# A change to a kernel

A Trainium2 kernel in raw Bass. Each change is traced through the code before it is run; then its result is given, and at the end why.

## The inputs

From the reference program:

~~~python
D_MODEL = 1024
BATCH = 1
SEQ = 256
DEPTH = 2
PLE_DIM = 256
EPS = 1e-6
CHUNK = 64
ROPE_THETA = 10000.0
RET_HEADS = 4
RET_DK = 128
RET_DV = 256
RET_QK = RET_HEADS * RET_DK
RET_V = RET_HEADS * RET_DV
GDN_HEADS = 8
GDN_DK = 128
GDN_DV = 128
GDN_QK = GDN_HEADS * GDN_DK
GDN_V = GDN_HEADS * GDN_DV
GDN_CONV_DIM = 2 * GDN_QK + GDN_V
CONV_WIDTH = 4
D_FF = 2816
N_EXPERTS = 8
TOP_K = 2
D_FF_EXPERT = 1408
N_DENSE = (DEPTH + 1) // 2
N_MOE = DEPTH // 2
OFF_RQ = RET_QK
OFF_RK = OFF_RQ + RET_QK
OFF_RV = OFF_RK + RET_V
OFF_RG = OFF_RV + RET_V
OFF_GQKV = OFF_RG + GDN_CONV_DIM
OFF_GZ = OFF_GQKV + GDN_V
OFF_GA = OFF_GZ + GDN_HEADS
OFF_GB = OFF_GA + GDN_HEADS
OFF_MG_RET = OFF_GB + D_MODEL
D_IN = OFF_MG_RET + D_MODEL
SPLIT_IDX = (OFF_RQ, OFF_RK, OFF_RV, OFF_RG, OFF_GQKV, OFF_GZ, OFF_GA, OFF_GB, OFF_MG_RET)
N_MIXERS = 2
N_A_LAYERS = (DEPTH + 1) // 2
N_B_LAYERS = DEPTH // 2
HG_EXPAND = 128
HG_HEADS = D_MODEL // HG_EXPAND
HG_KDIM = HG_EXPAND
HG_CHUNK = 32
def setup_inputs(seed=0):
    out = dict(first_inputs(seed))
    for name, value in second_inputs(seed + 1).items():
        if name != "x":
            out[name + "_2"] = value
    return out
def setup_inputs(seed=0):
    import zlib
    import numpy as np
    out = dict(_drawn_inputs(seed))
    spreads = {}
    factors = {'norm_ple': 8.0}
    for name, (base, spread) in spreads.items():
        noise = np.random.default_rng([zlib.crc32(name.encode()), seed]).standard_normal(out[name].shape)
        drawn = base * np.exp(spread * noise) if base else spread * noise
        out[name] = jnp.asarray(drawn.astype(out[name].dtype))
    for name, factor in factors.items():
        out[name] = (out[name] * factor).astype(out[name].dtype)
    return out
~~~

## The kernel

This version passes the check below. Parts that the changes do not touch are left out, as marked.

~~~python
from contextlib import ExitStack
import numpy as np
import concourse.bass as bass
from concourse import mybir
F32 = mybir.dt.float32
U32 = mybir.dt.uint32
I32 = mybir.dt.int32
ALU = mybir.AluOpType
ACT = mybir.ActivationFunctionType
AX = mybir.AxisListType.X
P = 128
T = 256
TT = T // P
D = 1024
KT = D // P
DEPTH = 2
# ... lines 17 to 28 left out
R = 6
SLOT = 2048
NEG = -1.0e30
def shape_constants():
    i = np.arange(P)
    f = np.float32
    up = (i[:, None] <= i[None, :]).astype(f)
    sup = (i[:, None] < i[None, :]).astype(f)
    one = np.ones((P, P), f)
    c = {"ident": np.eye(P, dtype=f),
         "mI": np.concatenate([up, one, up], 1), "mS": np.concatenate([sup, one, sup], 1)}
    lg = np.log1p(-np.exp2(-5.0 - np.arange(RET_H)))
    for h in range(RET_H):
        rel = i[None, :] - i[:, None]
        dg = np.where(rel >= 0, np.exp(np.maximum(rel, 0) * lg[h]), 0.0)
        off = np.exp((rel + P) * lg[h])
        c[f"ret{h}"] = (np.concatenate([dg, off, dg], 1) * P ** -0.5).astype(f)
    for n in range(7):
        b = 1 << n
        same = (i[:, None] // (2 * b)) == (i[None, :] // (2 * b))
        c[f"mg{n}"] = (same & ((i[:, None] // b) % 2 == 0) & ((i[None, :] // b) % 2 == 1)).astype(f)
    for n, d in enumerate(DIL):
        diff = i[:, None] - i[None, :]
        dg = (diff >= 0) & (diff % d == 0)
        off = (diff % d == 0) & (((diff + P) // d <= P))
# ... lines 54 to 72 stand in the diff
    return c
def cols(v):
    return v.reshape(-1, P).T
def host_layout(x):
    consts = shape_constants()
    b = {n: consts.pop(n) for n in ("ident", "mI", "mhalf", "eps")}
# ... lines 79 to 81 left out
    b["first"] = np.zeros((P, 0), np.float32)
    b.update(consts)
    for l in range(DEPTH):
# ... lines 85 to 89 left out
        b[f"conv{l}"] = x["conv_w"][l].reshape(4, 24, P).transpose(2, 1, 0).reshape(P, 96)
        b[f"alog{l}"] = np.broadcast_to(x["a_log"][l][None, :], (P, GH))
        b[f"dtb{l}"] = np.broadcast_to(x["dt_bias"][l][None, :], (P, GH))
        b[f"wab{l}"] = x["w_in"][l][:, OFF_GA:OFF_MR].reshape(KT, P, 16).transpose(1, 0, 2).reshape(P, P)
        b[f"pT{l}"] = x["p"][l, 0].T.reshape(2, P, T).transpose(1, 0, 2).reshape(P, 2 * T)
# ... lines 95 to 97 left out
    b["router"] = x["router"][0].reshape(KT, P, EXPERTS).transpose(1, 0, 2).reshape(P, KT * EXPERTS)
# ... lines 99 to 101 left out
def build(nc, columns, ins, out, unit_freed):
    ctx = ExitStack()
    with ctx:
# ... lines 105 to 113 left out
        h = sb("h", [P, KT, T])
        xn = sb("xn", [P, TT, D])
        uT = sb("uT", [P, KT, T])
# ... lines 117 to 119 left out
        def col(name, a=0, b=None):
            o, w = columns[name]
            return small[:, o + a:o + (w if b is None else b)]
# ... lines 123 to 125 left out
        ident, ones = col("ident"), col("mI", P, T)
        triu = col("mI", 0, P)
        triu_ones = col("mI", 0, T)
        eps, mhalf = col("eps"), col("mhalf")
# ... lines 130 to 148 left out
        psum_full = sem("psum_full")
# ... lines 150 to 155 left out
        rope_in, rope_cos, rope_out = sem("rope_in"), sem("rope_cos"), sem("rope_out")
# ... lines 157 to 192 left out
        def slab_list():
            def wide(name, w, k0, n, c0, c):
                slabs.append((name, w[k0:k0 + n * P, c0:c0 + c].rearrange("(k p) c -> p k c", p=P), n, c))
            def linear(name, w, c0, width, kt=KT):
# ... lines 197 to 201 left out
            for l in range(DEPTH):
# ... lines 203 to 211 left out
                linear(f"mggdn{l}", w, OFF_MG, D)
                linear(f"brgdn{l}", ins["w_br_gdn"][l], 0, D)
                linear(f"wo{l}", ins["w_out"][l], 0, D)
                ffn(f"ffn{l}", DENSE_E if l % 2 == 0 else EXPERTS)
                wide(f"ple{l}", ins["w_ple"][l], 0, 2, 0, D)
                linear(f"plg{l}", ins["w_ple_gate"][l], 0, D)
            for l in range(DEPTH):
                if l % 2 == 0:
                    w = ins["hgrn_w_in_2"][0]
                    linear("hq", w, 0, D)
                    linear("hf", w, D, D)
                    linear("hv", w, 2 * D, D)
                    linear("hgt", w, 3 * D, D)
                    linear("ho", ins["hgrn_w_out_2"][0], 0, D)
                else:
                    w = ins["attn_w_in_2"][0]
                    for g in range(3):
                        for j in range(3):
                            linear(f"at{g}{j}", w, (3 * g + j) * D, D)
                    linear("ao", ins["attn_w_out_2"][0], 0, D)
                ffn(f"sffn{l}", DENSE_E)
        slab_list()
        def ffn_weights(name):
# ... lines 235 to 237 left out
            elif name == "ffn1":
# ... lines 239 to 270 left out
        def tick(s_, by=1):
            ticks[id(s_)] = ticks.get(id(s_), 0) + by
            last[0] = (s_, ticks[id(s_)])
            if s_ is psum_full:
                full_at[current[0]] = last[0]
            return s_
        def take_unit(pe, name, slot=None):
            if slot is None:
                slot = next_slot[0] % ring_pairs[0]
                next_slot[0] = slot + 1
            slot_of[name], pair_before[name] = slot, holds.get(slot)
            holds[slot] = current[0] = name
            if pair_before[name] in freed:
                k_, v_ = freed[pair_before[name]]
                pe.wait_ge(by_name[k_], v_)
            return ps[slot]
        def filled(name):
            full_at[name] = last[0]
        def full(eng, name):
            eng.wait_ge(*full_at[name])
            return ps[slot_of[name]]
        def free(name):
            freed_now[name] = (name_of[id(last[0][0])], last[0][1])
# ... lines 294 to 314 left out
        def linear_t(pe, slab, unit, src=uT, first=None, early=False):
            acc = take_unit(pe, unit)
            for half in range(2):
                w = take_slab(pe, slab)
                for m in range(4):
                    mm = linear_t_tile(pe, acc, w, half, m, src, first if m == 0 else None)
                    if early and half == 1 and m == 1:
                        mm.then_inc(tick(psum_full), 1)
# ... lines 323 to 325 left out
        def linear_t_tile(pe, acc, w, half, m, src, first=None):
# ... lines 327 to 333 left out
        def linear_n(pe, slab, unit, src=uT, halves=2):
            acc = take_unit(pe, unit)
# ... lines 336 to 349 left out
        def u_wait(pe, name, k):
            if name in MOD_BEFORE:
                pe.wait_ge(u_shift, KT * list(MOD_BEFORE).index(name) + k + 1)
            else:
                pe.wait_ge(u_ready, KT * U_ORDER.index(name) + k + 1)
# ... lines 355 to 357 left out
        def sq_dve(dve, name, i):
            n, sqb = S_ORDER.index(name), squares(name)
            dve.wait_ge(sq_done, 4 * n + i + 1)
            if i == 0:
                dstep(dve, dve.tensor_tensor(half_sum, flat8(sqb)[:, 0:2 * T], flat8(sqb)[:, 2 * T:4 * T], ALU.add))
                dstep(dve, dve.tensor_tensor(sq_acc, half_sum[:, 0:T], half_sum[:, T:2 * T], ALU.add))
            elif i == 1:
                dstep(dve, dve.tensor_tensor(sq_acc, sq_acc, sqb[:, 4, :], ALU.add))
                dstep(dve, dve.tensor_tensor(sq_acc, sq_acc, sqb[:, 5, :], ALU.add))
            else:
                dve.tensor_tensor(sq_acc, sq_acc, sqb[:, 6, :], ALU.add).then_inc(tick(sq_sum), 1)
        def stat_pe(pe, name):
            n, sqb = S_ORDER.index(name), squares(name)
            acc = take_unit(pe, f"st{name}")
# ... lines 372 to 379 left out
            mm.then_inc(tick(psum_full), 1)
            acc = take_unit(pe, f"rb{name}")
            pe.wait_ge(diag_done, n + 1)
            pe.matmul(acc[:, 0:T], ones, rdiag, start=True, stop=True).then_inc(tick(psum_full), 1)
        def stat_dve(dve, name):
            n = S_ORDER.index(name)
            dve.tensor_scalar(msq, full(dve, f"st{name}")[:, 0:2], 1.0 / D, EPS, ALU.mult, ALU.add).then_inc(tick(ms_done), 1)
# ... lines 387 to 396 left out
        def turn_pe(pe, name, src):
            pe.wait_ge(nat_ready, T_ORDER.index(name) + 1)
            for half in range(2):
                acc = take_unit(pe, f"t{half}{name}")
# ... lines 401 to 404 left out
                mm.then_inc(tick(psum_full), 1)
        def turn_dve(dve, name, dst, gain, shift=None, same=False):
            unit = f"t0{name}"
            acc = full(dve, unit)
            for k in range(4):
                g = gain[:, 0:1] if same else gain[:, k:k + 1]
                if shift is None:
                    i_ = dve.tensor_scalar(dst[:, k, :], acc[:, k * T:(k + 1) * T], g, None, ALU.mult)
                else:
                    i_ = dve.tensor_scalar(dst[:, k, :], acc[:, k * T:(k + 1) * T], g, shift[:, k:k + 1], ALU.mult, ALU.add)
            i_.then_inc(tick(t_ready_lo), 1)
            free(unit)
        def turn_act(act, name, dst, gain, shift=None, same=False):
            unit = f"t1{name}"
            acc = full(act, unit)
            for k in range(4):
                g = gain[:, 0:1] if same else gain[:, 4 + k:5 + k]
                b = 0.0 if shift is None else shift[:, 4 + k:5 + k]
                i_ = act.activation(dst[:, 4 + k, :], acc[:, k * T:(k + 1) * T], ACT.Identity, bias=b, scale=g)
# ... lines 424 to 435 left out
        def shift_act(act, name, shift):
# ... lines 437 to 439 left out
            for k in range(KT):
                act.wait_ge(u_mul, KT * list(MOD_BEFORE).index(name) + k + 1)
                act.activation(uT[:, k, :], uT[:, k, :], ACT.Identity, bias=shift[:, k:k + 1]).then_inc(tick(u_shift), 1)
        def norm_dve(dve, name, gain, shift=None):
            rb = stat_dve(dve, name)
            for k in range(KT):
                i_ = dve.scalar_tensor_tensor(uT[:, k, :], h[:, k, :], gain[:, k:k + 1], rb, ALU.mult, ALU.mult)
                i_.then_inc(tick(u_ready if shift is None else u_mul), 1)
            free(f"rb{name}")
        H_BEFORE = {"ffn0": 1, "ple0": 2, "mix1": 3, "ffn1": 4, "ple1": 5, "final": 6,
                    "smix0": 7, "sffn0": 8, "smix1": 9, "sffn1": 10}
# ... lines 451 to 463 stand in the diff
                act.wait_ge(rope_out, n - 1)
            i_ = act.activation(rope_x[n % 2], acc[:, :], ACT.Copy)
            i_.then_inc(tick(rope_in), 1)
            free(unit)
        def rope_pool(pool, n, dst, cos):
# ... lines 469 to 484 stand in the diff
        o_ret = area(4, 2048).rearrange("p (t d) -> p t d", t=TT)
        o_gdn = area(6, 2048).rearrange("p (t d) -> p t d", t=TT)
        cv = area(8, 6144).rearrange("p (k t) -> p k t", t=T)
        vb = area(14, 2048).rearrange("p (t d) -> p t d", t=TT)
        oT = xn.rearrange("p t d -> p (t d)").rearrange("p (k t) -> p k t", t=T)
        s_ret = [area(16 + k * 0.375, 384) for k in range(2)]
# ... lines 491 to 510 left out
        gbeta = small_tile(32).rearrange("p (n c) -> p n c", c=4)
        RET_ORDER = ["s0", "s1", "o0", "s2", "o1", "s3", "o2", "o3"]
        def mixer_pe(pe, l):
            stat_pe(pe, f"mix{l}")
            for j in range(2):
                linear_t(pe, f"rqk{l}", f"rqk{l}{j}", first=None if j else f"mix{l}")
            if l == 0:
# ... lines 518 to 524 stand in the diff
            pe.wait_ge(ret_v, 2 * l + 2)
            for what in RET_ORDER:
                n = int(what[1])
                acc = take_unit(pe, f"ret{what}{l}")
                if what[0] == "s":
                    q, k = (qk_ret[:, (4 * a + n) * T:(4 * a + n + 1) * T] for a in range(2))
                    pe.matmul(acc[:, 0:T], k[:, 0:P], q, start=True, stop=True)
# ... lines 532 to 539 left out
                mm.then_inc(tick(psum_full), 1)
                if what == "o1":
                    linear_t(pe, f"gqkv{l}", f"gqkv{l}0")
            for j in range(6):
                if j:
                    linear_t(pe, f"gqkv{l}", f"gqkv{l}{j}")
                if j < 2:
                    continue
                pe.wait_ge(sq_out, 4 * l + j - 1)
                acc = take_unit(pe, f"nrm{l}{j - 2}")
# ... lines 550 to 552 left out
                mm.then_inc(tick(psum_full), 1)
            acc = take_unit(pe, f"ab{l}")
            wab = col(f"wab{l}").rearrange("p (k c) -> p k c", c=16)
            for t in range(TT):
                for k in range(KT):
                    mm = pe.matmul(acc[:, t * 16:(t + 1) * 16], uT[:, k, t * P:(t + 1) * P], wab[:, k, :],
                                   start=(k == 0), stop=(k == KT - 1))
            mm.then_inc(tick(psum_full), 1)
# ... lines 561 to 563 left out
            for t in range(TT):
                acc = take_unit(pe, f"v{l}{t}")
                for n in range(GH):
                    mm = pe.transpose(acc[:, n * P:(n + 1) * P], cv[:, 16 + n, t * P:(t + 1) * P], ident)
                mm.then_inc(tick(psum_full), 1)
            pe.wait_ge(g_ready, l + 1)
            acc = take_unit(pe, f"gc{l}")
# ... lines 571 to 574 left out
            mm.then_inc(tick(psum_full), 1)
# ... lines 576 to 590 left out
        def beside_pe(pe, l, i):
# ... lines 592 to 598 left out
            if i % 8 == 0:
                take_unit(pe, unit, 3)
# ... lines 601 to 606 left out
        def solve_pe(pe, l, half):
            def spread(n):
                i = l * GH + n
                pe.wait_ge(ab_bc, i + 1)
                acc = take_unit(pe, f"sp{l}{n}")
# ... lines 612 to 615 left out
                pe.matmul(acc[:, 640:768], b[:, 3, :], ident, start=True, stop=True).then_inc(tick(psum_full), 1)
            def gram(n):
                i = l * GH + n
                pe.wait_ge(kb_out, i + 1)
                acc = take_unit(pe, f"gr{l}{n}")
# ... lines 621 to 624 left out
                pe.matmul(acc[:, 768:896], k[:, P:T], q[:, P:T], start=True, stop=True).then_inc(tick(psum_full), 1)
# ... lines 626 to 639 left out
            acc = take_unit(pe, f"x0{l}{half}")
            for i in range(8):
                mm = pe.transpose(acc[:, i * P:(i + 1) * P], XT[:, i, :], ident)
            mm.then_inc(tick(psum_full), 1)
            for lev in range(1, 7):
                pe.wait_ge(c_out, 7 * s + lev + 1)
                pe.wait_ge(x_out, 13 * s + 2 * lev)
                acc = take_unit(pe, f"m{lev}{l}{half}")
                for i in range(8):
                    mm = pe.matmul(acc[:, i * P:(i + 1) * P], CT[:, i, :], X[:, i, :], start=True, stop=True)
                mm.then_inc(tick(psum_full), 1)
                beside_pe(pe, l, 24 * half + 10 + 2 * lev)
                pe.wait_ge(m_out, 6 * s + lev)
                if lev < 6:
                    acc = take_unit(pe, f"p{lev}{l}{half}")
                    for i in range(8):
                        mm = pe.matmul(acc[:, i * P:(i + 1) * P], XT[:, i, :], MS[:, i, :], start=True, stop=True)
                    mm.then_inc(tick(psum_full), 1)
                acc = take_unit(pe, f"q{lev}{l}{half}")
                for i in range(8):
                    mm = pe.matmul(acc[:, i * P:(i + 1) * P], MS[:, i, :], XT[:, i, :], start=True, stop=True)
                mm.then_inc(tick(psum_full), 1)
                beside_pe(pe, l, 24 * half + 11 + 2 * lev)
            pe.wait_ge(x_out, 13 * s + 13)
            acc = take_unit(pe, f"u1{l}{half}")
# ... lines 665 to 667 left out
            mm.then_inc(tick(psum_full), 1)
            pe.wait_ge(u_out, 2 * s + 1)
            acc = take_unit(pe, f"r{l}{half}")
            for i in range(HALF):
                mm = pe.matmul(acc[:, i * P:(i + 1) * P], AT[:, i, P:T], U1[:, i * P:(i + 1) * P], start=True, stop=True)
            mm.then_inc(tick(psum_full), 1)
            pe.wait_ge(r_out, s + 1)
            acc = take_unit(pe, f"u2{l}{half}")
# ... lines 676 to 678 left out
            mm.then_inc(tick(psum_full), 1)
            pe.wait_ge(u_out, 2 * s + 2)
            acc = take_unit(pe, f"o{l}{half}")
# ... lines 682 to 687 left out
            mm.then_inc(tick(psum_full), 1)
        def mixer_act(act, l):
# ... lines 690 to 704 left out
            for j in range(6):
# ... lines 706 to 710 left out
                if j == 0:
                    act.wait_ge(rope_out, 2 * l + 2)
# ... lines 713 to 716 left out
                w = col(f"conv{l}")
# ... lines 718 to 728 left out
            act.activation(nea, col(f"alog{l}"), ACT.Exp).then_inc(tick(ab_abs), 1)
# ... lines 730 to 740 left out
            turn_act(act, f"oret{l}", oT, col(f"ret_gn{l}"))
# ... lines 742 to 763 left out
            turn_act(act, f"ogdn{l}", oT, col(f"gdn_gn{l}"), same=True)
# ... lines 765 to 786 left out
            free(unit)
            act.activation(root, root, ACT.Exp, scale=-0.5).then_inc(tick(nrm_root), 1)
        def mixer_dve(dve, l):
            if l == 0:
                for i in range(3):
                    sq_dve(dve, "mix0", i)
            norm_dve(dve, f"mix{l}", col(f"norm_mix{l}"))
# ... lines 794 to 800 stand in the diff
                acc = full(dve, unit)
                if what[0] == "s":
                    i_ = dve.tensor_tensor(s_ret[n % 2], acc[:, 0:384], col(f"ret{n}"), ALU.mult)
                    i_.then_inc(tick(ret_s), 1)
                    free(unit)
                    continue
                for t in range(TT):
# ... lines 808 to 812 left out
                for t in range(TT):
                    i_ = dve.tensor_scalar(brs[:, t:t + 1], bag[:, 2 * t + 1:2 * t + 2], EPS, None, ALU.add)
# ... lines 815 to 835 left out
            for j in range(6):
# ... lines 837 to 840 left out
                w = col(f"conv{l}")
                for tap in (2, 1, 0):
                    for a in range(4):
                        c = (4 * j + a) * 4 + tap
                        i_ = dve.scalar_tensor_tensor(cacc[j % 2][:, a, :], cin[j % 2][:, a, tap:tap + T], w[:, c:c + 1],
                                                      cacc[j % 2][:, a, :], ALU.mult, ALU.add)
# ... lines 847 to 853 left out
            dve.tensor_tensor(g2(gx), ga, col(f"dtb{l}").unsqueeze(1).broadcast_to([P, TT, GH]), ALU.add).then_inc(tick(ab_x), 1)
# ... lines 855 to 857 left out
            i_ = dve.scalar_tensor_tensor(gx, gx, 0.0, gab, ALU.max, ALU.add)
            dstep(dve, i_)
            free(f"ab{l}")
            i_ = dve.scalar_tensor_tensor(gbeta[:, :, 0:2].rearrange("p c t -> p t c"), g2(gx), -1.0,
                                     nea.unsqueeze(1).broadcast_to([P, TT, GH]), ALU.mult, ALU.mult)
            i_.then_inc(tick(g_ready), 1)
            dve.wait_ge(g_ready, l + 1)
            for t in range(TT):
                unit = f"v{l}{t}"
                acc = full(dve, unit)
                i_ = dve.tensor_tensor(vb[:, t, :].rearrange("p (n c) -> p n c", c=P), acc[:, :].rearrange("p (n c) -> p n c", c=P),
                                       gbeta[:, :, 2 + t].unsqueeze(2).broadcast_to([P, GH, P]), ALU.mult)
# ... lines 870 to 875 left out
            turn_dve(dve, f"oret{l}", oT, col(f"ret_gn{l}"))
            for half in range(2):
                solve_dve(dve, l, half)
            turn_dve(dve, f"ogdn{l}", oT, col(f"gdn_gn{l}"), same=True)
# ... lines 880 to 882 left out
        def merge_dve(dve, l, br, j):
# ... lines 884 to 894 left out
            else:
                dstep(dve, dve.tensor_tensor(btmp, acc[:, :], gate, ALU.mult))
                free(unit)
                dve.tensor_tensor(m, m, btmp, ALU.add).then_inc(tick(merged_out), 1)
        def add_h(dve, units, following):
            for i, (a, b) in enumerate(PARTS):
# ... lines 901 to 907 left out
                dve.tensor_tensor(hh, hh, acc[:, (a % 4) * T:(a % 4 + b - a) * T], ALU.add).then_inc(tick(h_new), 1)
# ... lines 909 to 913 left out
        def solve_dve(dve, l, half):
# ... lines 915 to 937 left out
            idb = ident.unsqueeze(1).broadcast_to([P, 8, P])
# ... lines 939 to 970 left out
        def head_norm_dve(dve, n, unit, gated, hsqr):
            dve.wait_ge(hn_sq, n + 1)
            dstep(dve, dve.tensor_reduce(hsum[:, 0:8], hsqr.rearrange("p (n c) -> p n c", c=P), AX, ALU.add))
            dve.tensor_scalar(hms[:, 0:8], hsum[:, 0:8], 1.0 / P, EPS, ALU.mult, ALU.add).then_inc(tick(hn_ms), 1)
            dve.wait_ge(hn_rs, n + 1)
            acc = full(dve, unit)
            i_ = dve.tensor_tensor(hsqr.rearrange("p (n c) -> p n c", c=P), acc[:, :].rearrange("p (n c) -> p n c", c=P),
                                   hrs[:, 0:8].unsqueeze(2).broadcast_to([P, 8, P]), ALU.mult)
# ... lines 979 to 985 left out
        def mixer_pool(pool, l):
# ... lines 987 to 989 left out
            for j in range(2):
                rope_pool(pool, 2 * l + j, qk_ret[:, j * 1024:(j + 1) * 1024], col("cos1"))
# ... lines 992 to 995 left out
            for half in range(2):
                s = 2 * l + half
                h0 = half * HALF
                def spread(n):
                    if l * GH + n >= 2:
                        pool.wait_ge(kb_out, l * GH + n - 1)
                    pool.tensor_copy(bc[n % 2], gbeta[:, n, :].unsqueeze(2).broadcast_to([P, 4, P])).then_inc(tick(ab_bc), 1)
                spread(h0)
                for n in range(h0, h0 + HALF):
# ... lines 1005 to 1010 left out
                    pool.tensor_tensor(decI[n % 2], dec[n % 2], col("mI"), ALU.mult).then_inc(tick(dec_mask), 1)
                    pool.tensor_tensor(decS[n % 2], dec[n % 2], col("mS"), ALU.mult).then_inc(tick(dec_mask), 1)
                pool.wait_ge(a_out, 2 * (l * GH + h0 + HALF))
                for lev in range(7):
# ... lines 1015 to 1018 left out
                    m = col(f"mg{lev}").unsqueeze(1).broadcast_to([P, HALF, P])
# ... lines 1020 to 1028 left out
        ADA_C = 6 * D // EXPERTS
        ADA_E = DEPTH * KT // 2
# ... lines 1031 to 1033 left out
        ada_part = [area(9, 6 * D), area(18, 6 * D)]
# ... lines 1035 to 1042 left out
        def ffn_pe(pe, name):
# ... lines 1044 to 1047 left out
            if name == "ffn1":
                u_wait(pe, name, KT - 1)
                acc = take_unit(pe, "router")
                wr = col("router").rearrange("p (k c) -> p k c", c=EXPERTS)
                for t in range(TT):
                    for k in range(KT):
                        mm = pe.matmul(acc[:, t * 8:(t + 1) * 8], uT[:, k, t * P:(t + 1) * P], wr[:, k, :],
                                       start=(k == 0), stop=(k == KT - 1))
                mm.then_inc(tick(psum_full), 1)
                pe.wait_ge(gate_b, 1)
                for q in range(2):
                    acc = take_unit(pe, f"gate{q}")
# ... lines 1060 to 1063 left out
                    mm.then_inc(tick(psum_full), 1)
            bank = [take_unit(pe, f"{name}{w}") for w in ("gate", "up", "y0", "y1")]
# ... lines 1066 to 1069 left out
            with pe.Fori(0, e_count) as e:
# ... lines 1071 to 1093 left out
                def down(g):
# ... lines 1095 to 1097 left out
                    for t0 in range(0, GROUPS[g], 2):
                        k_n = min(2, GROUPS[g] - t0)
                        w = slab(D, k_n)
# ... lines 1101 to 1144 left out
        def ffn_dve(dve, name, gain, shift=None):
# ... lines 1146 to 1161 left out
            with dve.Fori(0, e_count) as e:
                for g in range(3):
# ... lines 1164 to 1167 left out
                    if name == "ffn1":
                        dve.tensor_tensor(raw[:, 0:n], sil[:, 0:n], bank[1][:, 0:n], ALU.mult).then_inc(tick(hid_raw), 1)
                        dve.wait_ge(hid_raw, e * 3 + (g + 1))
                        dve.tensor_tensor(hg, raw[:, 0:n].rearrange("p (a t) -> p a t", t=T),
                                          gateb[:, bass.ds(e, 1), :].broadcast_to([P, GROUPS[g], T]), ALU.mult).then_inc(tick(hid_out), 1)
# ... lines 1173 to 1206 left out
        def ffn_pool(pool, name):
            stat_pool(pool, name)
            if name == "ffn1":
                pool.wait_ge(rt_l, 1)
                pool.tensor_copy(gbc, gates.unsqueeze(2).broadcast_to([P, 16, P])).then_inc(tick(gate_b), 1)
        plb = area(0, 2048)
        plg = area(16, 2048).rearrange("p (k t) -> p k t", t=T)
        def ple_pe(pe, l):
            w = take_slab(pe, f"ple{l}")
            pT = col(f"pT{l}").rearrange("p (k t) -> p k t", t=T)
            for j in range(2):
# ... lines 1218 to 1222 left out
                mm.then_inc(tick(slab_used if j else psum_full), 1)
# ... lines 1224 to 1254 left out
        def ple_dve(dve, l):
# ... lines 1256 to 1260 left out
            for i, (a, b) in enumerate(PARTS):
# ... lines 1262 to 1264 left out
                dve.tensor_tensor(flat8(h)[:, c], flat8(h)[:, c], flat8(plg)[:, c], ALU.add).then_inc(tick(h_new), 1)
# ... lines 1266 to 1278 left out
        def ada_slabs():
            return [(l, a) for a in range(KT // 2) for l in range(DEPTH)]
# ... lines 1281 to 1283 left out
        def ada_sum_dve(dve, e, i):
# ... lines 1285 to 1287 left out
            for k in range(2):
# ... lines 1289 to 1293 left out
                else:
                    i_ = dve.scalar_tensor_tensor(part, w, x, part, ALU.mult, ALU.add)
                i_.then_inc(tick(ada_sum), 1)
        def ada_pe(pe):
            pe.wait_ge(ada_sum, ADA_FREE + 2 * ADA_E * EXPERTS)
            acc = take_unit(pe, "ada")
            for l in range(DEPTH):
                for c in range(6 * KT):
                    mm = pe.matmul(acc[:, l * 6 * KT + c:l * 6 * KT + c + 1], ada_part[l][:, c * P:(c + 1) * P],
                                   ones[:, 0:1], start=True, stop=True)
            mm.then_inc(tick(psum_full), 1)
        def ada_bias_dve(dve):
            acc = full(dve, "ada")
            for l in range(DEPTH):
                i_ = dve.tensor_tensor(col(f"adab{l}"), col(f"adab{l}"), acc[:, l * 6 * KT:(l + 1) * 6 * KT], ALU.add)
            dstep(dve, i_)
            free("ada")
        def ada_dve(dve, l):
            dstep(dve, dve.tensor_copy(mod, col(f"adab{l}")))
            for dst, c, g in ((gmix, 8, 0), (grow, 16, 1), (gmix2, 32, 2), (grow2, 40, 3)):
                i_ = dve.scalar_tensor_tensor(dst, mod[:, c:c + 8], 1.0, col(f"ng{l}{g}"), ALU.add, ALU.mult)
# ... lines 1315 to 1342 left out
        def post_dve(dve, name, following):
# ... lines 1344 to 1347 left out
            for i, (a, b) in enumerate(PARTS):
                c = slice(a * T, b * T)
                dve.wait_ge(y_out, base + i + 1)
                i_ = dve.tensor_tensor(yg[:, a:b, :], yg[:, a:b, :], rb.unsqueeze(1).broadcast_to([P, b - a, T]), ALU.mult)
# ... lines 1352 to 1354 left out
                dve.tensor_tensor(flat8(h)[:, c], flat8(h)[:, c], flat8(yg)[:, c], ALU.add).then_inc(tick(h_new), 1)
# ... lines 1356 to 1373 left out
        def hgrn_pe(pe):
# ... lines 1375 to 1384 left out
            for t in range(TT):
                acc = take_unit(pe, f"kn{t}")
                for n in range(GH):
                    mm = pe.transpose(acc[:, n * P:(n + 1) * P], ke[:, n, t * P:(t + 1) * P], ident)
                mm.then_inc(tick(psum_full), 1)
            for t in range(TT):
                acc = take_unit(pe, f"ha{t}")
# ... lines 1392 to 1394 left out
                mm.then_inc(tick(psum_full), 1)
            pe.wait_ge(hg_nat, 2)
            pe.wait_ge(hg_v, 2)
            def grow_state(c):
                t, r = c // 4, HG_C * (c % 4)
                acc_u = take_unit(pe, f"hu{c}")
# ... lines 1401 to 1403 left out
                mm.then_inc(tick(psum_full), 1)
            for t in range(TT):
                pe.wait_ge(hg_a, t + 1)
                acc = take_unit(pe, f"ho{t}")
# ... lines 1408 to 1410 left out
                for c in range(4 * t, 4 * t + 4):
                    r = HG_C * (c % 4)
                    if c:
# ... lines 1414 to 1418 left out
                        if c % 4 == 3:
                            current[0] = f"ho{t}"
                            mm.then_inc(tick(psum_full), 1)
                    if c % 4 < 3:
                        grow_state(c)
                    elif c < NC - 1:
# ... lines 1425 to 1431 left out
        def hgrn_act(act):
# ... lines 1433 to 1453 left out
            for unit, dst, f_ in (("hv0", hv, ACT.Copy), ("hv1", hv, ACT.Copy), ("hgt0", hg, ACT.Silu), ("hgt1", hg, ACT.Silu)):
                j = int(unit[-1])
                act.activation(dst[:, :, j * 512:(j + 1) * 512], full(act, unit)[:, :].rearrange("p (t c) -> p t c", t=TT), f_).then_inc(tick(hg_v if f_ == ACT.Copy else hg_gt), 1)
# ... lines 1457 to 1465 left out
            turn_act(act, "so0", oT, col("hgng"))
            post_act(act, "spost0", ["wo0", "wo1"], grow)
        def hgrn_dve(dve):
# ... lines 1469 to 1473 left out
            dstep(dve, dve.tensor_scalar(oml, lbs, -1.0, 1.0, ALU.mult, ALU.add))
            flat = lambda x, j: x[:, 4 * j:4 * j + 4, :].rearrange("p a t -> p (a t)")
            dve.memset(aT.rearrange("p t n c -> p (t n c)"), 0.0)
            for j in range(2):
                dve.wait_ge(hg_f, 2 * j + 2)
                for n in range(4 * j, 4 * j + 4):
                    dve.tensor_scalar(hf[:, n, :], hf[:, n, :], oml[:, n:n + 1], lbs[:, n:n + 1], ALU.mult, ALU.add)
                    i_ = dve.tensor_scalar(hk[:, n, :], hk[:, n, :], oml[:, n:n + 1], None, ALU.mult)
                i_.then_inc(tick(hg_ff), 1)
            for j in range(2):
                dve.wait_ge(hg_ln, j + 1)
                for n in range(4 * j, 4 * j + 4):
                    i_ = dve.tensor_tensor_scan(hb[:, n, :], col("reset"), hf[:, n, :], 0.0, ALU.mult, ALU.add)
# ... lines 1487 to 1489 left out
                dve.tensor_tensor(ke[:, 4 * j:4 * j + 4, :].rearrange("p n (c s) -> p (n c) s", s=HG_C),
                                  bj[:, :, HG_C - 1:HG_C].broadcast_to([P, 4 * NC, HG_C]), bj, ALU.subtract).then_inc(tick(hg_b), 1)
# ... lines 1492 to 1500 left out
            for t in range(TT):
                unit = f"ha{t}"
                acc = full(dve, unit)
                m = col("hg").bitcast(U32).unsqueeze(1).broadcast_to([P, GH, P])
                dve.copy_predicated(aT[:, t], m, acc[:, :].rearrange("p (n c) -> p n c", c=P)).then_inc(tick(hg_a), 1)
                free(unit)
            def state(c):
# ... lines 1508 to 1515 left out
                dstep(dve, dve.tensor_tensor(s_tmp, S[c % 2], lasts[:, :, c:c + 1].broadcast_to([P, GH, P]), ALU.mult))
                dve.tensor_tensor(S[(c + 1) % 2], s_tmp, v, ALU.add).then_inc(tick(hg_s), 1)
# ... lines 1518 to 1527 left out
            turn_dve(dve, "so0", oT, col("hgng"))
            post_dve(dve, "spost0", "sffn0")
        PAIRS = GH // 2
        cos2, sin2 = area(24, T), area(24.25, T)
# ... lines 1532 to 1541 left out
        def attention_order():
            lin = []
            for g in range(3):
                chunks = [("lin", g, j) for j in range(6)]
                seq = [chunks[0]]
                for j in range(1, 5):
                    seq += [chunks[j], ("rope", g, j - 1)]
# ... lines 1549 to 1561 left out
        ROPE0 = 2 * DEPTH
        def chunk_dst(g, j):
            return (aq, aq, ak, ak)[j][g][:, 4 * (j % 2):4 * (j % 2) + 4, :].rearrange("p a t -> p (a t)")
        def attn_pe(pe):
            stat_pe(pe, "smix1")
            for what, g, j in AT_SEQ:
                i = g * PAIRS + j
                if what == "lin":
                    if j < 4:
                        linear_t(pe, f"at{g}{j // 2}", f"al{g}{j}", first="smix1" if g == 0 and j == 0 else None)
# ... lines 1572 to 1578 stand in the diff
                    for n in range(2):
                        q, k = aq[g][:, 2 * j + n, :], ak[g][:, 2 * j + n, :]
                        pe.matmul(acc[:, n * 512:n * 512 + P], q[:, 0:P], k[:, 0:P], start=True, stop=True)
                        mm = pe.matmul(acc[:, n * 512 + P:n * 512 + 384], q[:, P:T], k, start=True, stop=True)
                    mm.then_inc(tick(psum_full), 1)
                elif what == "t":
                    pe.wait_ge(at_p, i + 1)
                    acc = take_unit(pe, f"aw{g}{j}")
# ... lines 1587 to 1589 left out
                    mm.then_inc(tick(psum_full), 1)
                else:
                    pe.wait_ge(at_t, i + 1)
                    pe.wait_ge(at_v, 2 * g + 2)
                    acc = take_unit(pe, f"ao{g}{j}")
# ... lines 1595 to 1601 left out
                    mm.then_inc(tick(psum_full), 1)
# ... lines 1603 to 1608 left out
        def attn_act(act):
# ... lines 1610 to 1612 left out
            act.activation(sin2, sin2, ACT.Sin).then_inc(tick(tab_sin), 1)
            act.activation(cos2, cos2, ACT.Sin).then_inc(tick(rope_tab), 1)
            for what, g, j in AT_SEQ:
                i = g * PAIRS + j
                if what == "lin":
                    if j < 4:
                        rope_act(act, ROPE0 + 4 * g + j, f"al{g}{j}")
# ... lines 1620 to 1625 left out
                elif what == "s":
# ... lines 1627 to 1633 left out
                elif what == "t":
# ... lines 1635 to 1645 left out
        C3 = 2 * np.pi - C1 - C2
        PI_IN = 3.1415925
        def attn_dve(dve):
# ... lines 1649 to 1651 left out
            dstep(dve, dve.tensor_scalar(ang, ang, col("freq2"), None, ALU.mult))
            dstep(dve, dve.tensor_scalar(kf, ang, 1.0 / (2 * np.pi), 12582912.0, ALU.mult, ALU.add))
            dstep(dve, dve.tensor_scalar(kf, kf, 12582912.0, None, ALU.subtract))
            for c in (C1, C2, C3):
                dstep(dve, dve.scalar_tensor_tensor(ang, kf, -c, ang, ALU.mult, ALU.add))
            dstep(dve, dve.tensor_scalar(sin2, ang, PI_IN, -PI_IN, ALU.min, ALU.max))
            dstep(dve, dve.tensor_scalar(cos2, sin2, float(np.pi / 2), None, ALU.add))
            dstep(dve, dve.tensor_scalar(kf, cos2, float(np.pi), -2 * np.pi, ALU.is_gt, ALU.mult))
            dstep(dve, dve.tensor_tensor(cos2, cos2, kf, ALU.add))
            dve.tensor_scalar(cos2, cos2, PI_IN, -PI_IN, ALU.min, ALU.max).then_inc(tick(at_part), 1)
            dve.wait_ge(rope_tab, 1)
# ... lines 1663 to 1669 stand in the diff
                    if g * PAIRS + j >= 2:
                        dve.wait_ge(at_t, g * PAIRS + j - 1)
                    v = ss[j % 2]
                    m = col(f"at{g}").unsqueeze(1).broadcast_to([P, 2, 384])
                    i_ = dve.scalar_tensor_tensor(v, acc[:, :].rearrange("p (n c) -> p n c", n=2)[:, :, 0:384], P ** -0.5, m, ALU.mult, ALU.add)
                    dstep(dve, i_)
# ... lines 1676 to 1680 left out
                elif what == "o":
# ... lines 1682 to 1687 left out
                    dst = ao[g][:, :, j * 256:(j + 1) * 256].rearrange("p t (n c) -> p t n c", c=P)
                    dve.tensor_tensor(dst, src, w4(rz[:, c:c + 4]).broadcast_to([P, TT, 2, P]), ALU.mult).then_inc(tick(at_o), 1)
# ... lines 1690 to 1695 left out
            dve.tensor_tensor(g3(wg), g3(lse), mx3.unsqueeze(1).broadcast_to([P, 3, 16]), ALU.subtract).then_inc(tick(at_part), 1)
            dve.wait_ge(at_lse, 2)
            dstep(dve, dve.tensor_tensor(wsum, wg[:, 0:16], wg[:, 16:32], ALU.add))
            dstep(dve, dve.tensor_tensor(wsum, wsum, wg[:, 32:48], ALU.add))
            dstep(dve, dve.reciprocal(wsum, wsum))
            dstep(dve, dve.tensor_tensor(g3(wg), g3(wg), wsum.unsqueeze(1).broadcast_to([P, 3, 16]), ALU.mult))
            for g in range(3):
                o = ao[g].rearrange("p t (n c) -> p t n c", c=P)
                i_ = dve.tensor_tensor(o, o, w4(wg[:, g * 16:(g + 1) * 16]).broadcast_to([P, TT, GH, P]), ALU.mult)
            dstep(dve, i_)
            dstep(dve, dve.tensor_tensor(ao[0], ao[0], ao[1], ALU.add))
            dve.tensor_tensor(ao[0], ao[0], ao[2], ALU.add).then_inc(tick(nat_ready), 1)
# ... lines 1708 to 1729 left out
        def _(act):
# ... lines 1731 to 1744 left out
            act.activation(cond, col("cond"), ACT.Silu).then_inc(tick(cond_out), 1)
# ... lines 1746 to 1749 left out
        def _(dve):
            def stages():
                for l in range(DEPTH):
                    yield lambda: mixer_dve(dve, l)
                    yield lambda: ffn_dve(dve, f"ffn{l}", col(f"norm_ffn{l}"))
# ... lines 1755 to 1764 left out
            dve.tensor_tensor(lbs, col("hglb"), col("hglb"), ALU.subtract).then_inc(tick(hg_lb), 1)
            run(stages())
        @block.gpsimd
        def _(pool):
# ... lines 1769 to 1781 left out
            def attn_pool(pool):
                stat_pool(pool, "smix1")
                pool.wait_ge(rope_tab, 1)
                for what, g, j in AT_SEQ:
                    if what == "rope":
                        if g == 2 and j % 2 == 0:
                            pool.wait_ge(at_s, PAIRS)
                        rope_pool(pool, ROPE0 + 4 * g + j, chunk_dst(g, j), cos2)
# ... lines 1790 to 1793 left out
        def _(sp):
            sp.dma_start(flat8(h), ins["x"]).then_inc(x_in, 16)
            n = 0
            for name, src, kt, c in slabs[:slab_n[0]]:
                if src is not None:
                    if n >= R:
                        sp.wait_ge(slab_used, n - R + 1)
                    dst = ring[:, n % R, 0:kt * c].rearrange("p (k c) -> p k c", c=c)
                    sp.dma_start(dst, src).then_inc(slab_in[n % R], 16)
                    n += 1
                    continue
                gate, up, down = ffn_weights(name)
                with sp.Fori(0, kt) as e:
                    for j, (what, a, b) in enumerate(ffn_slabs()):
                        sp.wait_ge(slab_used, e * PER_E + (n + j - R + 1))
                        slot = (n + j) % R
                        if what == "d":
                            dst = ring[:, slot, 0:b * D].rearrange("p (k c) -> p k c", c=D)
                            src = down(e, a * P, b * P).rearrange("a (k p) c -> p (a k) c", p=P)
                        else:
                            w = GROUPS[a] * P
                            dst = ring[:, slot, 0:4 * w].rearrange("p (k c) -> p k c", c=w)
                            src = (gate if what == "g" else up)(e, b * 512, sum(GROUPS[:a]) * P, w)
                            src = src.rearrange("a (k p) c -> p (a k) c", p=P)
                        sp.dma_start(dst, src).then_inc(slab_in[slot], 16)
# ... lines 1819 to 1829 left out
_BIG = ["x", "w_in", "w_br_ret", "w_br_gdn", "w_out", "w_ple", "w_ple_gate", "ffn_w_gate", "ffn_w_up", "ffn_w_down",
        "exp_w_gate", "exp_w_up", "exp_w_down", "ada_w_2", "hgrn_w_in_2", "hgrn_w_out_2", "attn_w_in_2", "attn_w_out_2",
        "ffn_w_in_2", "ffn_w_out_2"]
def layout(inputs):
    x = {k: np.asarray(v) for k, v in inputs.items()}
    blocks = host_layout(x)
    columns, at = {}, 0
    for k, v in blocks.items():
        columns[k] = (at, v.shape[1])
        at += v.shape[1]
# ... lines 1840 to 1845 stand in the diff
    import concourse.bacc as bacc
    from concourse.bass_utils import run_bass_kernel_spmd
    arrays, columns = layout(inputs)
    def write(nc, freed):
        ins = {k: nc.dram_tensor(f"in_{k}", a.shape, mybir.dt.from_np(a.dtype), kind="ExternalInput").ap()
               for k, a in arrays.items()}
        out = nc.dram_tensor("out_h", (P, KT * T), F32, kind="ExternalOutput").ap()
# ... lines 1853 to 1857 left out
    r = run_bass_kernel_spmd(nc, [{f"in_{k}": a for k, a in arrays.items()}], core_ids=[0])
    return r.results[0]["out_h"].reshape(P, KT, T).transpose(2, 1, 0).reshape(1, T, D)
~~~

## The check

Each version is built for the chip and then run in the instruction-level simulator with its race detector on. The run must end, and the outputs must be finite and agree with the reference within bounds. A version can fail by a data race, a semaphore race, a deadlock, NaN or inf, wrong values, a read of memory that it has not written, or a refusal by the build. The simulator fills memory that was never written with NaN and refuses most reads of bytes that still belong to an earlier tile.

## Change 1, to the kernel above

~~~diff
--- before.py
+++ after.py
@@ -54,19 +54,15 @@
         c[f"at{n}"] = np.where(np.concatenate([dg, off, dg], 1), 0.0, NEG).astype(f)
     c["hg"] = ((i[:, None] <= i[None, :]) & (i[:, None] // HG_C == i[None, :] // HG_C)).astype(f)
     c["reset"] = np.tile((np.arange(T) % HG_C != 0).astype(f), (P, 1))
-    for name, half in (("rot1", 64), ("rot2", 16)):
-        m = np.zeros((P, P), f)
-        for k in range(half):
-            m[k + half, k] = -1.0
-            m[k, k + half] = 1.0
-        c[name] = m
     half = 64
     fr = (np.float32(10000.0) ** (-np.arange(half, dtype=f) / np.float32(half))).astype(f)
     ang = (np.arange(T, dtype=f)[None, :] * fr[:, None]).astype(f).astype(np.float64)
     ang = np.concatenate([ang, ang], 0)
     c["cos1"], c["sin1"] = np.cos(ang).astype(f), np.sin(ang).astype(f)
+    c["sin1"][half:] *= -1.0
     fr = (np.float32(500000.0) ** (-np.arange(0, 32, 2, dtype=f) / np.float32(32))).astype(f)
-    c["freq2"] = np.concatenate([fr, fr, np.zeros(96, f)])[:, None]
+    c["freq2"] = np.zeros((P, 1), f)
+    c["freq2"][0:16, 0], c["freq2"][32:48, 0] = fr, -fr
     c["eps"] = np.full((P, 1), EPS, f)
     c["mhalf"] = np.full((P, 16), -0.5, f)
     c["halfpi"] = np.full((P, 1), np.pi / 2, f)
@@ -451,13 +447,6 @@
         MOD_BEFORE = {"smix0": 1, "sffn0": 1, "smix1": 2, "sffn1": 2}
         rope_x = [area(24 - 4 - k, 1024) for k in range(2)]
         rope_tmp = area(22, 1024)
-        def rope_pe(pe, n, unit, rot):
-            pe.wait_ge(rope_in, n + 1)
-            acc = take_unit(pe, unit)
-            for j in range(2):
-                mm = pe.matmul(acc[:, j * 512:(j + 1) * 512], rot, rope_x[n % 2][:, j * 512:(j + 1) * 512],
-                               start=True, stop=True)
-            mm.then_inc(tick(psum_full), 1)
         def rope_act(act, n, unit):
             acc = full(act, unit)
             if n >= 2:
@@ -469,16 +458,18 @@
             pool.wait_ge(rope_in, n + 1)
             pool.tensor_tensor(dst.rearrange("p (a t) -> p a t", a=4), rope_x[n % 2].rearrange("p (a t) -> p a t", a=4),
                                cos.unsqueeze(1).broadcast_to([P, 4, T]), ALU.mult).then_inc(tick(rope_cos), 1)
-        def rope_dve(dve, n, unit, dst, sin):
-            acc = full(dve, unit)
+        def rope_dve(dve, n, dst, sin, half):
+            dve.wait_ge(rope_in, n + 1)
             if n:
                 dve.wait_ge(rope_out, n)
-            i_ = dve.tensor_tensor(rope_tmp.rearrange("p (a t) -> p a t", a=4), acc[:, :].rearrange("p (a t) -> p a t", a=4),
-                                   sin.unsqueeze(1).broadcast_to([P, 4, T]), ALU.mult)
+            for a in (0, half):
+                b = half - a
+                i_ = dve.tensor_tensor(rope_tmp[a:a + half].rearrange("p (a t) -> p a t", a=4),
+                                       rope_x[n % 2][b:b + half].rearrange("p (a t) -> p a t", a=4),
+                                       sin[b:b + half].unsqueeze(1).broadcast_to([half, 4, T]), ALU.mult)
             dstep(dve, i_)
-            free(unit)
             dve.wait_ge(rope_cos, n + 1)
-            dve.tensor_tensor(dst, dst, rope_tmp, ALU.add).then_inc(tick(rope_out), 1)
+            dve.tensor_tensor(dst[0:2 * half], dst[0:2 * half], rope_tmp[0:2 * half], ALU.add).then_inc(tick(rope_out), 1)
         qk_ret = area(0, 2048)
         v_ret = area(2, 2048).rearrange("p (t d) -> p t d", t=TT)
         merged = area(2, 2048).rearrange("p (k t) -> p k t", t=T)
@@ -518,7 +509,6 @@
                 pe.wait_ge(rest_in, 16)
             for j in range(2):
                 linear_n(pe, f"rv{l}", f"rv{l}{j}")
-                rope_pe(pe, 2 * l + j, f"rope{l}{j}", col("rot1"))
             for j in range(2):
                 linear_n(pe, f"rg{l}", f"rg{l}{j}")
             pe.wait_ge(rope_out, 2 * l + 2)
@@ -794,7 +784,7 @@
             if l == 0:
                 dve.wait_ge(rest_in, 16)
             for j in range(2):
-                rope_dve(dve, 2 * l + j, f"rope{l}{j}", qk_ret[:, j * 1024:(j + 1) * 1024], col("sin1"))
+                rope_dve(dve, 2 * l + j, qk_ret[:, j * 1024:(j + 1) * 1024], col("sin1"), 64)
             for what in RET_ORDER:
                 n = int(what[1])
                 unit = f"ret{what}{l}"
@@ -1572,7 +1562,7 @@
                     else:
                         linear_n(pe, f"at{g}{j // 2}", f"al{g}{j}")
                 elif what == "rope":
-                    rope_pe(pe, ROPE0 + 4 * g + j, f"ar{g}{j}", col("rot2"))
+                    continue
                 elif what == "s":
                     pe.wait_ge(rope_out, ROPE0 + 4 * g + 4)
                     acc = take_unit(pe, f"as{g}{j}")
@@ -1663,7 +1653,7 @@
             w4 = lambda x: x.rearrange("p (n t) -> p t n", t=TT).unsqueeze(3)
             for what, g, j in AT_SEQ:
                 if what == "rope":
-                    rope_dve(dve, ROPE0 + 4 * g + j, f"ar{g}{j}", chunk_dst(g, j), sin2)
+                    rope_dve(dve, ROPE0 + 4 * g + j, chunk_dst(g, j), sin2, 32)
                 elif what == "s":
                     unit = f"as{g}{j}"
                     acc = full(dve, unit)
@@ -1840,6 +1830,9 @@
     arrays = {k: np.ascontiguousarray(x[k]) for k in _BIG}
     arrays["x"] = np.ascontiguousarray(x["x"][0].T.reshape(KT, P, T).transpose(1, 0, 2).reshape(P, KT * T))
     arrays["small"] = np.ascontiguousarray(np.concatenate(list(blocks.values()), 1))
+    lane = np.concatenate([np.arange(16), np.arange(32, 48), np.arange(16, 32), np.arange(48, P)])
+    w = x["attn_w_in_2"].reshape(1, D, 3, 3, KT, P)
+    arrays["attn_w_in_2"] = np.ascontiguousarray(np.concatenate([w[:, :, :, 0:2][..., lane], w[:, :, :, 2:3]], 3).reshape(1, D, 9 * D))
     arrays["pos"] = np.ascontiguousarray(np.broadcast_to(x["positions_2"], (P, T)))
     return arrays, columns
 def kernel(**inputs):
~~~

### Trace

1. The hunks, in order.
- Constants: `rot1` and `rot2` go. Rows 64..127 of `sin1` are negated. `freq2` becomes `fr` on rows 0..15, `-fr` on rows 32..47 and zero elsewhere.
- `rope_pe` is removed, with its `rope_in` wait, its PSUM unit and its `psum_full` increment.
- `rope_dve` now waits on `rope_in`, reads `rope_x[n % 2]` from SBUF and writes `rope_tmp` in two partition halves. The final add covers `0:2 * half`. `full` and `free` go.
- `mixer_pe` drops its two rope units per layer.
- `mixer_dve` passes `half = 64`.
- `attn_pe` skips "rope".
- `attn_dve` passes `half = 32`.
- `layout` permutes the q and k columns of `attn_w_in_2` inside each 128-wide head.

2. Are the retention values preserved? The old matmul gives out[k] = -x[k+64] and out[k+64] = x[k], each times sin. Trip a=0, b=64: `rope_tmp[0:64] = rope_x[64:128] * sin[64:128]`, and those rows are now -sin, so the result is -x[k+64]·sin. Trip a=64, b=0: `rope_tmp[64:128] = rope_x[0:64] * sin[0:64]` = x[k]·sin. Both equal the old values. `c["sin1"][half:]` uses `half = 64`, assigned just above, and `cos1` is unchanged.

3. Are the attention values preserved? The shape (1, D, 3, 3, KT, P) matches column `(3 * g + j) * D` plus head·128 plus lane. `lane` puts old 0..15 at new 0..15, old 32..47 at 16..31, old 16..31 at 32..47. q and k (j = 0, 1) get the same permutation, so the scores are unchanged, and v is left alone.
- Trip a=0, b=32: rows 0..15 get new x[32..47] = old x[16..31], times sin(-θ), which is -x[k+16]·sin θ as before. Rows 16..31 get x[48..63]·sin 0 = 0.
- Trip a=32, b=0: rows 32..47 get old x[0..15]·sin θ, which is right for old lanes 16..31. Rows 48..63 get 0.
- `cos2` on rows 32..47 is cos(-θ) = cos θ, and 1 on the zero-frequency rows. Rows 64..127 of `dst` receive x·1 from the pool and no add, where the old code added 0.

4. Does the range reduction survive negative angles? `kf = ang / 2π + 12582912.0` with the constant 1.5·2^23: for angles of a few hundred radians either sign, the sum stays between 2^23 and 2^24, so rounding to an integer holds. The clamp to ±`PI_IN` is symmetric. `cos2 = sin2 + π/2` lies in [-π/2, 3π/2] and wraps only above π, independent of the original sign.

5. Are the new operands legal? Both SBUF inputs start at partition `b`, so they share a start partition; the Trainium skill, VectorE: DVE Perf Modes, states the refusal and the hang only for two SBUF inputs with differing starts. The output starts at `a`, another quadrant. The four cases are 64 partitions from 64 to 0 and from 0 to 64, and 32 partitions from 32 to 0 and from 0 to 32, all on 32-partition boundaries. That page's model tracks input and output start quadrants separately. The final add has all three operands at partition 0. No PSUM operand remains.

6. Is every byte read written first? With `half = 32`, only `rope_tmp[0:64]` is written and only `rope_tmp[0:2 * half]` is read. `rope_x[n % 2]` is written whole by `act.activation(rope_x[n % 2], acc[:, :], ACT.Copy)`, which increments `rope_in`. `dve.wait_ge(rope_in, n + 1)` precedes both multiplies, with n = 0..3 in the mixers and 4..15 in attention.

7. Can ACT overwrite `rope_x` under the DVE read? ACT at n ≥ 2 does `act.wait_ge(rope_out, n - 1)`. At n=2 that is value 1, posted by the add of n=0; at n=15 it is 14, posted by the add of n=13, the same parity. That add follows `dstep(dve, i_)` and `dve.wait_ge(rope_cos, n + 1)`, so the pool read is also covered. `dstep` is left out; it is attached to the second multiply only. The Trainium skill, PSUM — Partial Sum Buffer, gives the VectorE queue as strict FIFO, and the first multiply precedes the second there, as with the grouped single increments in `turn_dve` and `ada_bias_dve`. The two multiplies write disjoint partitions. Reuse of `rope_tmp` is held by `dve.wait_ge(rope_out, n)`.

8. What went with `rope_pe`? `pe.wait_ge(rope_in, n + 1)` told PE that ACT had drained units `rqk{l}{j}` and `al{g}{j}`. `rope_act` still calls `free(unit)` after ticking `rope_in`, and `take_unit` waits on `freed[pair_before[name]]` for whichever unit held the slot. Slots come from `next_slot[0] % ring_pairs[0]`, so removing units shifts the slots while the waits follow the names. `psum_full` values come from `tick` and are consumed through `full_at`, so the dropped increments renumber themselves. `full_at[current[0]]` is set per unit taken and no rope unit is asked for any more.

9. Can the shifted ring deadlock? The value of `ring_pairs` is left out. The mixer order is now rqk0, rqk1, rv0, rv1, rg0, rg1, ret units. Each slot's predecessor lies earlier in PE order than the new unit, and the ACT and DVE consumers of the mixer units run in PE's order on the printed lines. DVE's rope stage now depends only on ACT and the pool, not on PE, which removes edges. In attention, DVE's "rope" entry waits on `rope_in` and `rope_cos`; the pool at g=2 waits `at_s ≥ PAIRS`, as before, and that comes from earlier "s" entries. PE still holds `pe.wait_ge(rope_out, ROPE0 + 4 * g + 4)` before the scores and `rope_out ≥ 2 * l + 2` before retention. The remainder of `AT_SEQ` is left out.

10. Did the removed `full(dve, unit)` order something else for DVE? It implied PE had finished `rv{l}{j}` or the later "lin" chunk. The rope stage touches only `rope_x`, `rope_tmp`, `sin` and `dst`. `sin1` is covered by `dve.wait_ge(rest_in, 16)` and `sin2` by `dve.wait_ge(rope_tab, 1)`. `dst` is added to only after `rope_cos`. `rope_tmp` is area 22, now written earlier: at n=0, 2 after `norm_dve` and `rope_in`, itself behind the first linear of that layer, so earlier-stage users of the area are upstream. In attention the write follows `rope_in` for the same chunk, one PE step earlier than before; some of the other occupants of area 22 are in left-out lines.

11. Weighing. Values match in both ropes, reads are of written rows, and the semaphore counts are derived. The riskiest new access is the DVE read of `rope_x[n % 2]` against ACT's writes, closed by `dve.wait_ge(rope_in, n + 1)` before it and `act.wait_ge(rope_out, n - 1)` after it. Residual risks are a refusal of the partition-shifted output and a race on area 22; the printed lines show neither. The forecast is a pass.

Verdict before the run: it passes the check (chance of passing: 80 in 100).

### Result

The version passed the check. It also gave the right result on a Trainium2 chip.

## Why change 1 passed

A near version deadlocked:

~~~text
DeadlockException: Deadlock detected!
simulate(): machine quiescent with 11 timeline(s) still parked — deadlock:
  Core 0: PE waits for ACT, ACT waits for PE.
  The program has branches, so an instruction said to be still to come may never run.
  Core 0: PE is stuck at I-4886 (EventSemaphore, just before kernel.py:1587): at_t (Sem191) is 0 and must be >= 1. ACT I-6934 (Activation, kernel.py:1624) would add 1, but comes 19 instructions after I-6908, where ACT is stuck; 11 more instructions would add to it.
[cut]
~~~

From that version to this one:

~~~diff
--- before.py
+++ after.py
@@ -1562,4 +1562,6 @@
                     else:
                         linear_n(pe, f"at{g}{j // 2}", f"al{g}{j}")
+                elif what == "rope":
+                    continue
                 elif what == "s":
                     pe.wait_ge(rope_out, ROPE0 + 4 * g + 4)
~~~

With `rope_pe` gone, PE has no work for "rope" entries, but `AT_SEQ` still holds them: `seq += [chunks[j], ("rope", g, j - 1)]`, and DVE and the pool use them. The chain in `attn_pe` ends in a bare `else:` meant for the output stage, so `elif what == "rope": continue` is what keeps those entries out of it. The rule comes from the code.

The near version lacks those two lines. Its first rope entry, g=0 and j=0, follows two "lin" chunks and falls into `else:` with `i = g * PAIRS + j` = 0, where `pe.wait_ge(at_t, i + 1)` needs 1. The message matches: at I-4886 "at_t (Sem191) is 0 and must be >= 1". The increment I-6934 lies 19 instructions after I-6908, where ACT waits for PE, likely in `full(act, unit)` for the third "lin" chunk, which PE never issues. That increment and the 11 more make 12 = 3 × `PAIRS`. In the original kernel the "rope" branch calling `rope_pe` caught these entries.

The new DVE read of `rope_x[n % 2]` is held by `dve.wait_ge(rope_in, n + 1)` before it and `act.wait_ge(rope_out, n - 1)` after it.

The trace in hindsight. Steps 2, 3, 6 and 7 decided it: signs, lane permutation and the `rope_in`/`rope_out` counts all recount correctly. The trace missed the nearest break: step 1 notes "`attn_pe` skips "rope"", but step 9 never asks where such an entry would go without `continue`. Step 4 guessed the angle range; step 7 rested on the left-out `dstep`, step 9 on `ring_pairs`, the rest of `AT_SEQ` and ACT's order over the mixer units (which it calls printed, though those lines of `mixer_act` are left out), step 10 on the other users of area 22. The build accepted the partition-shifted outputs and the chip run gave right values with them; the race detector reported nothing on area 22.

To carry over. When one engine's work for an entry of a shared schedule list is removed, check which branch that entry now reaches in that engine's if/elif chain; a bare `else` can take it and wait on a semaphore that only later work increments.
